# A change to a kernel

A Trainium2 kernel in raw Bass. Each change is traced through the code before it is run; then its result is given, and at the end why.

## The inputs

From the reference program:

~~~python
D_MODEL = 1024
BATCH = 1
SEQ = 256
DEPTH = 2
CHUNK = 64
HEAD_DIM = 64
QBLOCK = 128
ROPE_THETA = 10000.0
EPS = 1e-6
NEG = -1e30
A_HEADS = 8
IDX_HEADS = 4
IDX_DIM = 64
IDX_TOPK_MAX = 256
B_HEADS = 8
B_PAST_CHUNKS = 8
B_REL_CLIP = 256
C_HEADS = 8
D_HEADS = 8
D_KV_HEADS = 2
D_GROUP = D_HEADS // D_KV_HEADS
D_WINDOW = 128
D_WINDOW_CHUNKS = -(-D_WINDOW // CHUNK)
D_FF = 2816
CONV_WIDTH = 3
N_EVEN = (DEPTH + 1) // 2
N_ODD = DEPTH // 2
EVEN_SPLITS = (A_HEADS * HEAD_DIM, A_HEADS * HEAD_DIM, A_HEADS * HEAD_DIM,
               IDX_HEADS * IDX_DIM, IDX_DIM, IDX_HEADS,
               B_HEADS * HEAD_DIM, B_HEADS * HEAD_DIM, B_HEADS * HEAD_DIM)
ODD_SPLITS = (C_HEADS * HEAD_DIM, C_HEADS * HEAD_DIM, C_HEADS * HEAD_DIM, C_HEADS,
              D_HEADS * HEAD_DIM, D_KV_HEADS * HEAD_DIM, D_KV_HEADS * HEAD_DIM)
EVEN_IN = sum(EVEN_SPLITS)
ODD_IN = sum(ODD_SPLITS)
EVEN_OUT = (A_HEADS + B_HEADS) * HEAD_DIM
DEPTH_2 = 1
CONV_CH = D_MODEL
CONV_K = 31
def setup_inputs(seed=0):
    out = dict(first_inputs(seed))
    for name, value in second_inputs(seed + 1).items():
        if name != "x":
            out[name + "_2"] = value
    return out
def setup_inputs(seed=0):
    import zlib
    import numpy as np
    out = dict(_drawn_inputs(seed))
    spreads = {}
    factors = {'sinks': 8.0,
     'conv_dw_b_2': 8.0,
     'conv_ln_g_2': 3.172,
     'conv_ln_b_2': 26.839,
     'delta_norm_g_2': 3.784,
     'g_pl_2': 23.722,
     'g_pl_proj_2': 9.739,
     'g_ffn_2': 2.715}
    for name, (base, spread) in spreads.items():
        noise = np.random.default_rng([zlib.crc32(name.encode()), seed]).standard_normal(out[name].shape)
        drawn = base * np.exp(spread * noise) if base else spread * noise
        out[name] = jnp.asarray(drawn.astype(out[name].dtype))
    for name, factor in factors.items():
        out[name] = (out[name] * factor).astype(out[name].dtype)
    return out
~~~

## The kernel

This version passes the check below. Parts that the changes do not touch are left out, as marked.

~~~python
from contextlib import ExitStack
import numpy as np
import concourse.bass as bass
from concourse import mybir
ALU = mybir.AluOpType
ACT = mybir.ActivationFunctionType
AX = mybir.AxisListType
F32 = mybir.dt.float32
F32R = mybir.dt.float32r
P = 128
TOK = 256
TT = TOK // P
D = 1024
KT = D // P
HD = 64
FF = 2816
FT = FF // P
EPS = 1e-6
SLOT = 2048
RAW = 3
RING = 3
AHEAD = RING - 1
MASKED = -8e30
TAKEN = -3e38
def stream_plan():
    plan = []
    def rows_major(key, weight, pieces):
        for half in range(2):
            plan.append(("columns", key, weight, pieces, half))
    def pair(key, weight, a, b):
        plan.append(("pair", key, weight, a, b))
    def down(key, weight, tiles):
        for i in range(tiles // 2):
            plan.append(("down", (key, i), weight, i))
    def out(key, weight):
        for g in range(4):
            plan.append(("down", (key, OUT_SLOT[g]), weight, OUT_SLOT[g]))
    for key, a, n in EVEN_BLOCKS:
        rows_major(("even", key), ("even_w_in", 0), [(a, n)])
    out("even_out", ("even_w_out", 0))
    for layer in range(2):
        if layer == 1:
            for key, pieces in ODD_BLOCKS:
                rows_major(("odd", key), ("odd_w_in", 0), pieces)
            out("odd_out", ("odd_w_out", 0))
        for j in range(FT):
            pair((f"up{layer}", j), ("ffn_w_up", layer), j * P, FF + j * P)
        down(f"down{layer}", ("ffn_w_down", layer), FT)
    plan.append(("narrow", "ab", ("w_in_2", 0), 6144, 32))
    for round_ in ROUNDS:
        for key, weight, a, b in round_:
            pair(key, (weight, 0), a, b)
    for i in range(KT // 2):
        pair(("delta_out", i), ("w_delta_out_2", 0), 2 * i * P, (2 * i + 1) * P)
    down("mix_out", ("w_o_2", 0), KT)
    for j in range(FT):
        pair(("up2", j), ("w_gate_up_2", 0), j * P, FF + j * P)
    down("down2", ("w_down_2", 0), FT)
    down("pl_proj", ("w_pl_proj_2", 0), 2)
    for b in GATE_ORDER:
        rows_major(("gate", b), ("w_pl_gate_2", 0), [(b * 512, 512)])
    return plan
def rounds():
    glu = [(("glu", j), "w_in_2", j * P, 1024 + j * P) for j in range(KT)]
    gates = [(("gates", j), "w_in_2", 6176 + j * P, 7200 + j * P) for j in range(KT)]
    z = [(("z", j), "w_in_2", 5120 + 2 * j * P, 5120 + (2 * j + 1) * P) for j in range(KT // 2)]
    out = [(("conv_out", i), "w_conv_out_2", 2 * i * P, (2 * i + 1) * P) for i in range(KT // 2)]
    other = [glu[0:2], [z[0]] + glu[2:4], [glu[4], z[1]], [z[2], glu[5], z[3]], [glu[6], gates[0]],
             [glu[7]] + gates[1:2], gates[2:3], gates[3:5]]
    made = []
    for r in range(HEADS):
        slots = [(("qk", r), "w_in_2", 2048 + r * P, 3072 + r * P)]
        if r % 2 == 0:
            slots.append((("v", r // 2), "w_in_2", 4096 + r * P, 4096 + (r + 1) * P))
        made.append(slots + other[r])
    return made + [gates[5:8], out]
OUT_SLOT = (2, 3, 0, 1)
GATE_ORDER = (1, 0)
GATE_UNITS = [(1, 0, None), (1, 1, None), (0, 0, None), (0, 1, 0), (0, 1, 1)]
HEADS = 8
LEVELS = [2, 4, 8, 16, 32, 64]
TICKS = 8
STEPS_FIRST = {1: 0, 2: 1, 3: 2}
STEPS_SECOND = {3: 3, 4: 4, 5: 5, 6: 6}
# ... lines 85 to 92 stand in the diff
               ("qa", 0, 512), ("ka", 512, 512), ("va", 1024, 512)]
ODD_BLOCKS = [("kvf", [(2056, 256), (1536, 8)]), ("qd", [(1544, 512)]), ("qc", [(0, 512)]),
              ("kc", [(512, 512)]), ("vc", [(1024, 512)])]
def pack_stream(inputs):
    plan = stream_plan()
    out = np.zeros((len(plan), P, SLOT), np.float32)
    for n, (kind, _, (name, i), *args) in enumerate(plan):
        w = inputs[name][i]
        if kind == "columns":
            pieces, half = args
            view = out[n].reshape(P, 4, 512)
            at = 0
            for a, c in pieces:
                view[:, :, at:at + c] = w[half * 512:(half + 1) * 512, a:a + c].reshape(4, P, c).transpose(1, 0, 2)
                at += c
        elif kind == "pair":
            view = out[n].reshape(P, KT, 2, P)
            for m, a in enumerate(args):
                view[:, :, m, :] = w[:, a:a + P].reshape(KT, P, P).transpose(1, 0, 2)
        elif kind == "narrow":
            a, c = args
            out[n].reshape(P, KT, 256)[:, :, 0:c] = w[:, a:a + c].reshape(KT, P, c).transpose(1, 0, 2)
        elif kind == "down":
            view = out[n].reshape(P, 2, D)
            view[:] = w[args[0] * 256:args[0] * 256 + 256].reshape(2, P, D).transpose(1, 0, 2)
    return out
class Packer:
    def __init__(self):
        self.at, self.parts, self.n = {}, [], 0
    def add(self, name, a):
        a = np.ascontiguousarray(a, np.float32).reshape(P, -1)
        self.at[name] = (self.n, a.shape[1])
        self.n += a.shape[1]
        self.parts.append(a)
    def packed(self):
        return np.concatenate(self.parts, 1), self.at
def constants_1():
    c = Packer()
    p = np.arange(P)[:, None]
    s = np.arange(TOK)[None, :]
    causal, window = [], []
    for t in range(TT):
        w = P * (t + 1)
        q = t * P + p
        causal.append(np.where(s[:, :w] <= q, 0.0, MASKED))
        near = q // 64 - s[:, :w] // 64
        window.append(np.where((near >= 0) & (near <= 2), 0.0, MASKED))
    c.add("causal", np.concatenate(causal, 1))
    c.add("window", np.concatenate(window, 1))
    c.add("upto", np.stack([(t * P + p <= s) for t in range(TT)], 1))
    half = np.arange(0, HD, 2, dtype=np.float32)
    inv = (np.float32(1.0) / (np.float32(10000.0) ** (half / np.float32(HD)))).astype(np.float32)
    ang = (np.arange(TOK, dtype=np.float32)[:, None] * inv[None]).astype(np.float32).astype(np.float64)
    cos, sin = np.cos(ang), np.sin(ang)
    tiled = lambda a: a.reshape(TT, P, HD).transpose(1, 0, 2)
    c.add("cos", tiled(np.concatenate([cos, cos], 1)))
    c.add("sin", tiled(np.concatenate([-sin, sin], 1)))
    return c.packed()
def constants_2():
    c = Packer()
    k = np.arange(P)[:, None]
    m = np.arange(P)[None, :]
    both = lambda forward, backward: np.stack([forward, backward], 1).astype(np.float32)
    c.add("cum", both(k <= m, k >= m))
    c.add("tail", both(k > m, k < m))
    c.add("off", np.where(both(k <= m, k >= m) > 0, 0.0, -1e30))
    for b in [1] + LEVELS:
        joined = (k // (2 * b) == m // (2 * b)) & (k // b != m // b)
        above, below = joined & (k < m), joined & (k > m)
        c.add(f"one_minus_join{b}", (k == m)[:, None, :] - (both(above, below) if b == 1 else both(below, above)))
    c.add("mean", np.full((P, 1), 1.0 / D))
    return c.packed()
def pack_params_1(inputs):
    c = Packer()
    for layer in range(2):
        c.add(f"conv_w{layer}", inputs["ffn_conv_w"][layer].reshape(3, 2 * FT, P).transpose(2, 0, 1))
        c.add(f"conv_b{layer}", inputs["ffn_conv_b"][layer].reshape(2 * FT, P).T)
    return c.packed()
def pack_params_2(inputs):
    c = Packer()
    c.add("taps5", inputs["qkv_conv_w_2"][0].reshape(5, 3 * HEADS, P).transpose(2, 0, 1))
# ... lines 174 to 198 left out
    def at(self, key=0):
        return self.sem, self.counted[key] if self.counted else 1
EVENTS = {
# ... lines 202 to 282 left out
    "qk_ratio_made": "q k times ratio, h",
# ... lines 284 to 316 left out
    "conv_rstd": "sum of all channel tiles; reciprocal deviation",
# ... lines 318 to 338 left out
LAYERS = [("even", [(key, n) for key, _, n in EVEN_BLOCKS]),
          ("odd", [(key, sum(c for _, c in pieces)) for key, pieces in ODD_BLOCKS])]
ROTATED = {"idx", "qa", "ka", "kvf", "qd"}
TURNED = {"idx": 3, "qa": 4, "ka": 4, "qb": 4, "kb": 4, "kvf": 2, "qd": 4, "qc": 4, "kc": 4}
def positions(blocks, tail):
    return [("proj", b, i) for b in range(len(blocks)) for i in range(4)] \
        + [("out", g, sub) if g is not None else None for g, sub in tail]
FIRST_PARTS = {"even": (0, 2, 3, 1), "odd": (1, 2, 3, 0)}
def out_order(layer, g):
    return (0, 1, 2, 3) if g else FIRST_PARTS[layer]
TAILS = {layer: [(g, sub) for g in range(4) for sub in out_order(layer, g)] for layer in ("even", "odd")}
POSITIONS = {layer: positions(blocks, TAILS[layer]) for layer, blocks in LAYERS}
FIRST_STEP = {"even": 4 * 3 + 3, "odd": 4 * 2 + 3}
NOTHING = ("none", 0)
POOL_HEADS = 8
def heads(a, b):
    return [("head", e) for e in range(a, b)]
STEPS = {"even": heads(0, 8) + [NOTHING] * 4 + heads(8, 16), "odd": heads(0, 16)}
def step_at(layer, s):
    return STEPS[layer][s] if 0 <= s < len(STEPS[layer]) else NOTHING
def head_at(layer, s):
    what, e = step_at(layer, s)
    return e if what == "head" else None
def logit_bank(layer, s):
    return 4 + sum(1 for step in STEPS[layer][:s] if step != NOTHING) % 2
def bank_before(layer, s):
    used = [step for step in STEPS[layer][:s] if step != NOTHING]
    return used[-2] if len(used) >= 2 else NOTHING
def pair_at(layer, s):
    e = head_at(layer, s)
    return e // 2 if e is not None and e % 2 else None
def mixed_tile(p):
    return 2 * OUT_SLOT[p // 2] + p % 2
def head_of(layer, e):
    return ("BA" if layer == "even" else "DC")[e // 8], e % 8
BLOCK_OF = {"B": ("qb", "kb", "vb"), "A": ("qa", "ka", "va"), "D": ("qd", "kvf", "kvf"), "C": ("qc", "kc", "vc")}
TURNS = {"even": {("proj", 1, 3): (0, 0), ("proj", 2, 0): (0, 1), ("proj", 2, 1): (1, 0), ("proj", 2, 2): (1, 1),
                  ("proj", 3, 1): (2, 0), ("proj", 3, 2): (2, 1), ("proj", 5, 1): (4, 0), ("proj", 5, 2): (4, 1),
                  ("proj", 6, 1): (5, 0), ("proj", 6, 2): (5, 1)},
         "odd": {("proj", b + 1, 1 + t): (b, t) for b in range(4) for t in range(TT)}}
SPINS = {0: (2, 3, 0), 1: (8, 2, 0), 2: (0, 0, 4), 3: (8, 2, 0), 5: (0, 0, 2), 6: (0, 4, 0), 7: (0, 0, 0)}
SPIN_BANK = {1: 7, 3: 7}
LEAD = RING
EARLY = 2
SPIN_BANK[5] = 2
AB_SPINS = (6, 2)
END_SPINS = (5, 8)
TURN_ORDER = {layer: list(turns.values()) for layer, turns in TURNS.items()}
INDEX_AT = {("proj", 2, 1): (0, 1), ("proj", 2, 2): (2, 3), ("proj", 2, 3): (4, 5), ("proj", 3, 0): (6, 7)}
FORGET_ROWS_AT = ("proj", 1, 3)
FORGET_SPLIT_AT = ("proj", 2, 0)
FORGET_AT = {("proj", 2, 1): range(0, 4), ("proj", 2, 2): range(4, 8)}
TOP_AT = {("proj", 3, 1): 1, ("proj", 3, 2): 2, ("proj", 4, 0): 1, ("proj", 4, 1): 1, ("proj", 4, 2): 1,
          ("proj", 5, 1): 1, ("proj", 5, 2): 1}
NORMS = len(GAINS) - 1
MIX_SLOTS = [("ab", -1, 0)] + [(slot[0], r, 2 * i) for r, slots in enumerate(ROUNDS) for i, slot in enumerate(slots)] \
    + [(("delta_out", i), len(ROUNDS), 0) for i in range(KT // 2)]
ORDINAL = {key: n for n, (key, _, _) in enumerate(MIX_SLOTS)}
READ_BY_ACT = {"gates"}
CONST1_AT, CONST2_AT = constants_1()[1], constants_2()[1]
CONVS = [key for key, _, _ in MIX_SLOTS if key[0] in ("qk", "v")]
ORDINAL_OF_CONV = {key: n for n, key in enumerate(CONVS)}
def slot_at(r, i):
    return ROUNDS[r][i // 2][0] if i // 2 < len(ROUNDS[r]) else None
def finished_slot(r, i):
    if i % 2 or r + i == 0:
        return None
    return slot_at(r, i - 1) if i else slot_at(r - 1, TICKS - 1)
def tanh_order():
    order = []
    for r in range(len(ROUNDS)):
        for i in range(TICKS):
            key = finished_slot(r, i)
            if key and key[0] in ("glu", "z"):
                order.append(key)
            if r < HEADS and i == 3:
                order.append(("conv", ("qk", r)))
            if r < HEADS and r % 2 == 0 and i == 5:
                order.append(("conv", ("v", r // 2)))
    return ({name: n % 2 for n, name in enumerate(order)},
# ... lines 419 to 425 stand in the diff
    for tick in range(TICKS * 8):
        for _ in range(TAP_COUNT[tick // TICKS % 2][tick % TICKS]):
            if todo and ready[todo[0][0]] < tick:
                ticks.setdefault(tick, []).append(todo.pop(0))
    assert not todo
    return ticks
TAPS = tap_schedule()
TAPS_END = {j: tick for tick, taps in TAPS.items() for j, k in taps if k == 30}
def build(nc, dram, counted, stop=None):
    plan = stream_plan()
    const1_at, const2_at = CONST1_AT, CONST2_AT
    param1_at, param2_at = PARAM1_AT, PARAM2_AT
    slot_of = {}
    for n, entry in enumerate(plan):
        slot_of[(entry[1], entry[4]) if entry[0] == "columns" else entry[1]] = n
    ctx = ExitStack()
    with ctx:
        S = {name: Event(ctx.enter_context(nc.semaphore(name)), counted.get(name)) for name in EVENTS}
        ident_loaded, consts_loaded, params_loaded, rows_loaded, bias_loaded, gain_loaded, consts2_loaded, \
            params2_loaded, p_loaded, stored = [ctx.enter_context(nc.semaphore(name)) for name in (
                "ident_loaded", "consts_loaded", "params_loaded", "rows_loaded", "bias_loaded", "gain_loaded",
                "consts2_loaded", "params2_loaded", "p_loaded", "stored")]
        gain_0_loaded, gain_5_loaded = [ctx.enter_context(nc.semaphore(f"gain_{k}_loaded")) for k in (0, 5)]
        x_loaded = [ctx.enter_context(nc.semaphore(f"x_loaded{t}")) for t in range(TT)]
        weights_loaded = [ctx.enter_context(nc.semaphore(f"weights_loaded{i}")) for i in range(RAW)]
        dve_step, pool_step = [ctx.enter_context(nc.semaphore(name)) for name in ("dve_step", "pool_step")]
        def sb(name, shape, dt=F32, where=ctx):
            return where.enter_context(nc.sbuf_tensor(name, shape, dt))
        raw = sb("raw", [P, RAW, SLOT])
        whi = sb("whi", [P, RING, SLOT], F32R)
        wlo = sb("wlo", [P, RING, SLOT], F32R)
        x = sb("x", [P, TT, D + 1])
        xn = sb("xn", [P, TT, D + 1])
        halves = sb("halves", [P, 2, KT * TOK + 64], F32R)
        xhi, xlo = [halves[:, m, 0:KT * TOK].rearrange("p (k c) -> p k c", k=KT) for m in range(2)]
        zhi, zlo = [halves[:, m, 48:48 + KT * TOK].rearrange("p (k c) -> p k c", k=KT) for m in range(2)]
        gain = sb("gain", [P, D])
        ident = sb("ident", [P, P])[:, :]
        rows = sb("rows", [P, dram["rows"].shape[1]])
        sumsq = sb("sumsq", [P, TT])
        rstd = sb("rstd", [P, TT])
        sumsq_5 = sb("sumsq_5", [P, TT])
        rstd_5 = sb("rstd_5", [P, TT])
        half_power = sb("half_power", [P, 4])
        pick_row = sb("pick_row", [P, 56], F32R)
        ones = sb("ones", [P, 8])
        first = ExitStack()
        cst1 = sb("cst1", [P, dram["consts1"].shape[1]], F32, first)
        par1 = sb("par1", [P, dram["params1"].shape[1]], F32, first)
        with ExitStack() as area:
            sb("space0", [P, 56], F32, area)
            hhi = sb("hhi", [P, FT, TOK], F32R, area)
            hlo = sb("hlo", [P, FT, TOK], F32R, area)
            cv = sb("cv", [P, 2, 2, TOK], F32, area)
            sg = sb("sg", [P, 2, TOK], F32, area)
            hf = sb("hf", [P, 2, TOK], F32, area)
            junk_4 = sb("junk_4", [P, D + 1], F32, area)
        with ExitStack() as area:
            temp = sb("temp", [P, 2, TT, 512], F32, area)
            rope_a = sb("rope_a", [P, 512], F32, area)
            rope_b = sb("rope_b", [P, 512], F32, area)
            v0 = sb("v0", [P, TT, 512], F32, area)
            v1 = sb("v1", [P, TT, 512], F32, area)
            fm = sb("fm", [P, 4, 4, TOK], F32, area)
            fmi = sb("fmi", [P, 3, TOK], F32, area)
            bias = sb("bias", [P, 8, 384], F32, area)
            picked = sb("picked", [P, TT, TOK], F32, area)
            score = sb("score", [P, TT, TOK], F32, area)
            rel = sb("rel", [P, 2, TOK], F32, area)
            prob = sb("prob", [P, 3, 3 * P], F32, area)
            probT = sb("probT", [P, 4, 3 * P], F32, area)
            sb("space2", [P, 56], F32, area)
            mhi = sb("mhi", [P, KT, TOK], F32R, area)
            mlo = sb("mlo", [P, KT, TOK], F32R, area)
            ks = sb("ks", [P, 3, TT, 64], F32, area)
            key_mean = sb("key_mean", [P, TT], F32, area)
            key_var = sb("key_var", [P, TT], F32, area)
            key_rstd = sb("key_rstd", [P, TT], F32, area)
            index_w = sb("index_w", [P, TT, 4], F32, area)
            top8 = sb("top8", [P, 8], F32, area)
# ... lines 506 to 576 left out
        ps = ctx.enter_context(nc.psum_tensor("ps", [P, 8, 512], F32))
# ... lines 578 to 676 left out
        def channel_tile(key, m):
            return m * HEADS + key[1] if key[0] == "qk" else 2 * HEADS + 2 * key[1] + m
# ... lines 679 to 700 left out
        def _(pool):
# ... lines 702 to 782 left out
            def prepare(h, i):
                if h >= HEADS:
# ... lines 785 to 809 left out
            def finish(h, i):
                if not 0 <= h < HEADS:
# ... lines 812 to 854 left out
        def _(pe):
# ... lines 856 to 1111 left out
            def prepare(h, i):
                if h >= HEADS:
                    return
                if i == 3:
                    c = ORDINAL_OF_CONV[("qk", h)]
                    pe.wait_ge(*S["conv_gated"].at(("qk", h)))
                    if h:
                        pe.wait_ge(*S["qk_ratio_made"].at(h - 1))
# ... lines 1120 to 1153 left out
            def query_products(h):
                if h >= HEADS:
# ... lines 1156 to 1192 left out
                    if h:
                        pe.wait_ge(*S["solution_sum"].at(h - 1))
                    for y in range(4):
                        last = nc.tensor.matmul(ps[:, 5, y * P:(y + 1) * P], by[:, y, :], turned[:, y, :], start=True, stop=True)
                    last.then_inc(*S["joined"].one((h, i, 5)))
                elif i < last_join - 1:
                    for y in range(4):
                        last = nc.tensor.matmul(ps[:, 4 + y // 2, y % 2 * TOK:(y % 2 + 1) * TOK], by[:, y, :],
                                                inv_t[:, h % 2:3:2 - h % 2, y, :], start=True, stop=True)
                        if y % 2:
                            last.then_inc(*S["joined"].one((h, i, 4 + y // 2)))
                else:
                    for y in range(4):
                        last = nc.tensor.matmul(ps[:, 5, y * P:(y + 1) * P], by[:, y, :], inv_t[:, h % 2, y, :],
                                                start=True, stop=True)
                    last.then_inc(*S["joined"].one((h, i, 5)))
            def level_first(h, i):
                if not 0 <= h < HEADS:
                    return
                if i in STEPS_FIRST:
                    level_step(h, STEPS_FIRST[i])
                if i == 7:
                    if h == HEADS - 1:
                        spin(END_SPINS[0], 7)
                    pe.wait_ge(*S["inverse_done"].at(h))
                    for y in range(4):
                        last = nc.tensor.matmul(ps[:, 4, y * P:(y + 1) * P], upper[:, h % 2, y, :], inv[:, y, :].bitcast(F32),
                                                start=True, stop=True)
                    last.then_inc(*S["check_product"].one(h))
            def level_second(h, i):
                if not 0 <= h < HEADS:
                    return
                if i == 0:
                    level_turn(h)
                if i in STEPS_SECOND:
                    level_step(h, STEPS_SECOND[i])
                if i == 7:
                    if h == HEADS - 1:
                        spin(END_SPINS[1], 7)
                    pe.wait_ge(*S["residual"].at(h))
                    pe.wait_ge(*S["inverse_t"].at((h, 7)))
                    for y in range(4):
                        last = nc.tensor.matmul(ps[:, 5, y * P:(y + 1) * P], prod[:, 1, y, :], inv_t[:, h % 2, y, :],
                                                start=True, stop=True)
                    last.then_inc(*S["correction"].one(h))
            def chain_first(h, i):
                if not 0 <= h < HEADS:
                    return
                if i == 0:
                    pe.wait_ge(*S["solution_sum"].at(h))
                    if h:
                        pe.wait_ge(*S["o_final"].at((h - 1, TT - 1)))
                    for r in range(2):
                        last = nc.tensor.matmul(ps[:, 6, r * P:(r + 1) * P], solved[:, first_tile(r), :], v_tok[:, h % 4, r, :],
                                                start=True, stop=True)
                    last.then_inc(*S["first_solved"].one(h))
                if i == 1:
                    pe.wait_ge(*S["rest_made"].at(h))
                    for r in range(2):
                        last = nc.tensor.matmul(ps[:, 6, (1 - r) * P:(2 - r) * P], solved[:, second_tile(r), :], rest[:, 1 - r, :],
                                                start=True, stop=True)
                    last.then_inc(*S["second_solved"].one(h))
            def chain_second(h, i):
                if not 0 <= h < HEADS:
                    return
                if i == 0:
                    pe.wait_ge(*S["first_values"].at((h, 1)))
                    for r in range(2):
                        last = nc.tensor.matmul(ps[:, 6, (1 - r) * P:(2 - r) * P], cross[:, h % 2, r, :],
                                                values[:, first_tile(r), :], start=True, stop=True)
                    last.then_inc(*S["crossed"].one(h))
                if i == 1:
                    pe.wait_ge(*S["second_values"].at((h, 1)))
                    for t in range(TT):
                        out = ps[:, 6, TOK + t * P:TOK + (t + 1) * P]
                        r = 1 - t
                        nc.tensor.matmul(out, qk_cross[:, h % 2, r, :], values[:, first_tile(r), :], start=True, stop=False)
                        nc.tensor.matmul(out, qk_ratio[:, h % 2, t, :], values[:, t, :], start=False, stop=False)
                        last = nc.tensor.matmul(out, qk_ratio[:, h % 2, 2 + t, :], values[:, 2 + t, :], start=False, stop=True)
                    last.then_inc(*S["o_product"].one(h))
# ... lines 1273 to 1278 stand in the diff
                    for q in range(4):
                        pe.wait_ge(*S["conv_centered"].at(("pair", q)))
                        nc.tensor.matmul(ps[:, 2, TOK:2 * TOK], C("mean").broadcast_to([P, P]), tanh[:, q % 2, 0:TOK],
                                         start=(q == 0), stop=(q == 3)).then_inc(*S["conv_square_used"].one(q))
                if i == 2:
                    pe.wait_ge(*S["conv_rstd"].at())
                    for t in range(TT):
                        last = nc.tensor.matmul(ps[:, 2, t * P:(t + 1) * P], conv_rsd[:, t:t + 1].broadcast_to([P, P]), ident,
                                                start=True, stop=True)
                    last.then_inc(*S["conv_mean"].one("rstd"))
            def turn_o(t):
                pe.wait_ge(*S["o_final"].at((HEADS - 1, t)))
                for half in range(2):
                    for i in range(4):
                        last = nc.tensor.transpose(ps[:, 4 + 2 * t + half, i * P:(i + 1) * P],
                                                   xn[:, t, (4 * half + i) * P:(4 * half + i + 1) * P], ident)
                    last.then_inc(*S["norm_turned"].one(("o", t, half)))
            def early(li, norm, j, t, halves=(0, 1)):
                n = slot_of[(f"up{li}", j)]
                if t == 0:
                    wait_low(pe, n)
                wh = used(whi, n).rearrange("p (k c) -> p k c", k=KT)
                wl = used(wlo, n).rearrange("p (k c) -> p k c", k=KT)
                for half in halves:
                    if j == 0:
                        wait_split(norm, t, (half,))
                    for kt in range(4 * half, 4 * half + 4):
                        last = three(ps[:, j, t * TOK:(t + 1) * TOK], xhi[:, kt, t * P:(t + 1) * P], xlo[:, kt, t * P:(t + 1) * P],
                                     wh[:, kt, :], wl[:, kt, :], kt == 0, kt == KT - 1)
                if t:
                    last.then_inc(*S["weights_used"].one(n))
            def turn_early(li, j):
                pe.wait_ge(*S["early_copied"].at((li, j)))
                for m in range(2):
                    for t in range(TT):
                        a = j * 512 + t * TOK + m * P
                        last = nc.tensor.transpose(ps[:, up_bank(j), m * TOK + t * P:m * TOK + (t + 1) * P], xn[:, 0, a:a + P], ident)
                last.then_inc(*S["early_turned"].one((li, j)))
            def up(li, norm):
                turn_norm(norm, 0)
                early(li, norm, 0, 0)
                if li == 2:
                    spin(4, 3)
                early(li, norm, 1, 0, (0,))
                turn_norm(norm, 1)
                early(li, norm, 1, 0, (1,))
                early(li, norm, 0, 1)
                early(li, norm, 1, 1)
                turn_early(li, 0)
                for j in range(EARLY, FT):
                    n = slot_of[(f"up{li}", j)]
                    wait_low(pe, n)
                    if j >= 4:
                        pe.wait_ge(*(S["hidden"].at((li, j - 4)) if li == 2 else S["taps_done"].at((li, j - 4, 1))))
                    wh = used(whi, n).rearrange("p (k m c) -> p k m c", k=KT, m=2)
                    wl = used(wlo, n).rearrange("p (k m c) -> p k m c", k=KT, m=2)
                    for m in range(2):
                        for kt in range(KT):
                            last = three(ps[:, up_bank(j), m * TOK:(m + 1) * TOK], wh[:, kt, m, :], wl[:, kt, m, :],
                                         xhi[:, kt, :], xlo[:, kt, :], kt == 0, kt == KT - 1)
                        if j == EARLY and m == 0:
                            turn_early(li, 1)
                    last.then_inc(*S["weights_used"].one(n))
            spread_gain()
            pe.wait_ge(ident_loaded, 16)
            turn_norm(0, 0)
            turn_norm(0, 1, (0,))
            for li, (layer, blocks) in enumerate(LAYERS):
                for at, place in enumerate(POSITIONS[layer]):
                    if place:
                        what, a, i = place
                        if what == "proj":
                            if (layer, a) == ("odd", 0) and i % 2 == 0:
                                turn_norm(2, i // 2)
                            project(layer, blocks, a, i, 2 * li)
                            if (layer, a, i) == ("even", 0, 0):
                                turn_norm(0, 1, (1,))
                        else:
                            out_part(layer, blocks, a, i)
                    if place in TURNS[layer]:
# ... lines 1359 to 1426 left out
        def _(act):
# ... lines 1428 to 1609 left out
            def evacuate(key):
# ... lines 1611 to 1613 left out
                if key[0] in ("qk", "v"):
                    c = ORDINAL_OF_CONV[key]
                    for m in range(2):
# ... lines 1617 to 1619 left out
                        act.activation(conv[:, c % 2, m, :], src[:, m * TOK:(m + 1) * TOK], ACT.Copy,
                                       scale=par_at("taps5", 2 * 3 * HEADS + channel_tile(key, m)))\
# ... lines 1622 to 1641 left out
            def prepare(h, i):
                if h >= HEADS:
                    return
                if i == 3:
# ... lines 1646 to 1648 left out
                    for y in range(4):
                        if y == 0 and h:
                            act.wait_ge(*S["qk_ratio_made"].at(h - 1))
# ... lines 1652 to 1671 left out
                if i == 6:
                    if h:
                        act.wait_ge(*S["qk_ratio_made"].at(h - 1))
# ... lines 1675 to 1705 left out
            def level(h, i):
                if not 0 <= h < HEADS:
# ... lines 1708 to 1713 left out
            def level_late(h, i):
                if not 0 <= h < HEADS:
# ... lines 1716 to 1722 left out
            def chain(h, i):
                if not 0 <= h < HEADS:
# ... lines 1725 to 1738 left out
            def finish(h, i):
                if not 0 <= h < HEADS:
# ... lines 1741 to 1810 left out
            for r in range(len(ROUNDS)):
                for i in range(TICKS):
# ... lines 1813 to 1819 left out
                    if r < HEADS and i == 3:
                        conv_tanh(("qk", r))
                    if r < HEADS and r % 2 == 0 and i == 5:
# ... lines 1823 to 1877 left out
        def _(dve):
# ... lines 1879 to 2202 left out
            def evacuate(key, part):
# ... lines 2204 to 2207 left out
                if key[0] in ("qk", "v"):
                    c = ORDINAL_OF_CONV[key]
                    for k in ((0, 1), (3, 4))[part]:
                        d = k - 2
                        for m in range(2):
# ... lines 2213 to 2217 left out
                            ins = dve.scalar_tensor_tensor(conv[:, c % 2, m, to], src[:, m * TOK:(m + 1) * TOK][:, of],
                                                           par_at("taps5", k * 3 * HEADS + channel_tile(key, m)),
# ... lines 2220 to 2281 left out
            def prepare(h, i):
                if h >= HEADS:
# ... lines 2284 to 2298 left out
            def query_ratio(h):
                if h >= HEADS:
# ... lines 2301 to 2305 left out
                dve.tensor_tensor(qk_cross[:, h % 2, :, :], ps[:, 2, P:3 * P].rearrange("p (r c) -> p r c", r=2),
                                  cross_ratio[:, :, :], ALU.mult).then_inc(*S["qk_ratio_made"].one(h))
# ... lines 2308 to 2314 left out
            def level_first(h, i):
                if not 0 <= h < HEADS:
                    return
                if i in JOINS_FIRST:
                    joins(h, JOINS_FIRST[i])
# ... lines 2320 to 2323 left out
            def level_second(h, i):
                if not 0 <= h < HEADS:
                    return
                if i in JOINS_SECOND:
                    joins(h, JOINS_SECOND[i])
# ... lines 2329 to 2335 left out
            def chain(h, i):
                if not 0 <= h < HEADS:
# ... lines 2338 to 2342 left out
            def finish(h, i):
                if not 0 <= h < HEADS:
# ... lines 2345 to 2443 left out
            for r in range(len(ROUNDS)):
                for i in range(TICKS):
# ... lines 2446 to 2456 left out
                    if r < HEADS and i == 3:
                        conv_gate(("qk", r))
                    if r < HEADS and r % 2 == 0 and i == 5:
# ... lines 2460 to 2551 left out
~~~

## The check

Each version is built for the chip and then run in the instruction-level simulator with its race detector on. The run must end, and the outputs must be finite and agree with the reference within bounds. A version can fail by a data race, a semaphore race, a deadlock, NaN or inf, wrong values, a read of memory that it has not written, or a refusal by the build. The simulator fills memory that was never written with NaN and refuses most reads of bytes that still belong to an earlier tile.

## Change 1, to the kernel above

~~~diff
--- before.py
+++ after.py
@@ -85,8 +85,8 @@
 COPIES_FIRST = {3: 2}
 COPIES_LATE = {1: 0, 2: 1, 3: 3, 4: 4, 5: 5, 6: 6}
 TURN_O_AT = {4: 0, 5: 1}
-JOINS_FIRST = {3: 3, 4: 4, 5: 5, 6: 6}
-JOINS_SECOND = {1: 1, 2: 2}
+JOINS_FIRST = {3: 3, 4: 4, 6: 6}
+JOINS_SECOND = {1: 1, 2: 2, 4: 5}
 PRODUCT_BANK = (3, 3, 3, 3, 6, 6)
 ROUNDS = rounds()
 EVEN_BLOCKS = [("idx", 1536, 324), ("qb", 1860, 512), ("kb", 2372, 512), ("vb", 2884, 512),
@@ -419,7 +419,7 @@
             {name: order[n - 2] if n >= 2 else None for n, name in enumerate(order)},
             {n % 2: name for n, name in enumerate(order)})
 TANH_OF, TANH_BEFORE, LAST_TANH = tanh_order()
-TAP_COUNT = ([8, 6, 0, 5, 0, 3, 7, 4], [8, 6, 0, 5, 3, 4, 6, 3])
+TAP_COUNT = ([5, 8, 2, 5, 2, 4, 7, 1], [5, 8, 2, 6, 4, 5, 6, 1])
 def tap_schedule():
     ready = {key[1]: r * TICKS + tick + 1 for key, r, tick in MIX_SLOTS if key[0] == "glu"}
     ticks, todo = {}, [(j, k) for j in range(KT) for k in range(31)]
@@ -1273,6 +1273,7 @@
             def conv_norm(i):
                 if i == 0:
                     pe.wait_ge(*S["conv_rstd"].at("sum"))
+                    pe.wait_ge(*S["qk_ratio_made"].at(HEADS - 1))
                     nc.tensor.matmul(ps[:, 2, 0:TOK], C("mean").broadcast_to([P, P]), conv_sum[:, :], start=True, stop=True)\
                         .then_inc(*S["conv_mean"].one())
                 if i == 1:
~~~

### Trace

1. The diff, in order.
- `JOINS_FIRST` loses `5: 5`, and `JOINS_SECOND` gains `4: 5`. DVE `joins(h, 5)` moves from `level_first` at tick 5 to `level_second` at tick 4.
- `TAP_COUNT` changes both eight-entry lists, so `TAPS` and `TAPS_END` change.
- `conv_norm(0)` on PE gains a wait on `qk_ratio_made` for head 7, ahead of the bank 2 matmul.

2. Joins: is one lost, doubled or swapped? Before, ticks 1 to 6 gave 1 (second), 2 (second), 3, 4, 5, 6 (all first). After, they give 1 second, 2 second, 3 first, 4 first, then 5 in tick 4 second, then 6 in tick 6 first. Each appears once per head. The sequence 1..6 is kept if first precedes second within a tick, which the PE tables need as well: `STEPS_FIRST` has 3:2 and `STEPS_SECOND` has 3:3. Increment order per head is therefore unchanged.

3. Does the earlier join 5 wait on something PE issues later? The PE steps are 0, 1, 2 at ticks 1, 2, 3 first, and 3, 4, 5, 6 at ticks 3 to 6 second.
- If join n prepares step n, join 5 now precedes step 5 (tick 5 second) by more than before, and any operand reuse points at step 4 or earlier, issued by tick 4 second.
- If join n consumes step n-1, step 4 is issued in tick 4 second, the same position.
- Neither reading needs a later PE step.
- A cycle would need PE to wait, before step 4, on DVE work issued after `level_second` in tick 4. The body of `joins`, the rest of `level_step` and the call order inside the tick are left out, so no such wait is shown.

4. Taps: does `assert not todo` hold? There are 8 * 31 = 248 taps. By `MIX_SLOTS`, glu 0..7 get ready values 5, 7, 13, 15, 21, 29, 37, 43, and a tap needs `ready < tick`.
- New sums are 34 and 37. Round 0 admits only ticks 6 and 7: 7 + 1 = 8 taps.
- The running totals after rounds 1 to 6 are 45, 79, 116, 150, 187, 221.
- Round 7 needs 27: 5, 8, 2, 6, 4 reach 246 at tick 60, and tick 61 takes the last two.
- No tile stalls: j=2 starts in tick 18 (ready 13), j=4 in tick 33 (ready 21), j=6 in tick 47 (ready 37), and j=7 in tick 54 (ready 43).
The list empties, so the assertion holds.

5. Where do tiles end? The old cumulative counts put the ends at ticks 12, 19, 25, 33, 40, 48, 56, 63. The new ones are 12, 19, 26, 33, 40, 46, 54, 61. Tile 2 is one tick later, and tiles 5, 6 and 7 are two ticks earlier. The consumers of `TAPS_END` are in left-out lines. Tap order by (j, k) is unchanged, so keyed counts stay in the same order. Tile 7 is ready at 43 and its first tap is at 54, so no tap precedes its input.

6. Does the earlier end expose bank 2? `conv_norm(0)` writes `ps[:, 2, 0:TOK]`, columns 0 to 255. DVE's `query_ratio` reads `ps[:, 2, P:3 * P]`, columns 128 to 383, and then increments `qk_ratio_made` with `.one(h)`. The Trainium skill's PSUM page says accesses by two engines to one bank and quadrant must be kept apart. With the last tap at 61, the conv sum may finish before head 7's ratio read. The added `pe.wait_ge(*S["qk_ratio_made"].at(HEADS - 1))` orders that printed read before the write.

7. Can the new wait hang? `at(key)` returns `self.counted[key]`. Key 7 is made, since `query_ratio` runs for every h below `HEADS`. The wait sits on PE beside the sum wait. Head 7's ratio needs PE's `query_products(7)`; `conv_norm(0)` follows all taps, whose end is tick 61. The call sites are left out. `conv_norm` being queued ahead of `query_products(7)` is a hanging case, and nothing printed puts it there. The wait is a monotone threshold on an event that PE already waits on through `at(h - 1)`, so it brings no new kind of wait.

8. Values: the same 31 taps accumulate in the same order per tile, and the joins keep their order. Neither arithmetic nor shapes change, and no tensor is added.

9. The riskiest new access is the conv-mean matmul into bank 2 beside the ratio read; the added wait closes it. The remaining exposure is join 5 and the tap events in left-out code. The forecast is a pass.

Verdict before the run: it passes the check (chance of passing: 75 in 100).

### Result

The version passed the check. It also gave the right result on a Trainium2 chip.

## Why change 1 passed

A near version failed with a data race:

~~~text
PsumBankConflict: PSUM bank conflict (core 0): PE WRITE(ps) and the earlier DVE READ(ps) both use PSUM bank 2, partitions 0-31, and nothing orders them: the earlier instruction is DVE instruction #1300 and engine PE is only synchronized with DVE instructions through #1297.
Prior Instruction I-14914 : DVE TensorTensor out=[dt.float32@qk_cross_set+256:[[512, 128], [1, 256]]] in=[dt.float32@ps_set+1152:[[4096, 128], [1, 256]], dt.float32@cross_ratio_set:[[256, 128], [1, 256]]] op=AluOpType.mult  update:S[qk_ratio_made]++1
[cut]
~~~

From that version to this one:

~~~diff
--- before.py
+++ after.py
@@ -1274,4 +1274,5 @@
                 if i == 0:
                     pe.wait_ge(*S["conv_rstd"].at("sum"))
+                    pe.wait_ge(*S["qk_ratio_made"].at(HEADS - 1))
                     nc.tensor.matmul(ps[:, 2, 0:TOK], C("mean").broadcast_to([P, P]), conv_sum[:, :], start=True, stop=True)\
                         .then_inc(*S["conv_mean"].one())
~~~

The place most easily broken is PSUM bank 2. `conv_norm(0)` on PE writes `ps[:, 2, 0:TOK]`, columns 0 to 255, while DVE's ratio code reads `ps[:, 2, P:3 * P]`, columns 128 to 383, into `qk_cross` and then increments `qk_ratio_made`. The wait on `conv_rstd` "sum" alone does not order that read.

The near version differs only by the missing line `pe.wait_ge(*S["qk_ratio_made"].at(HEADS - 1))`. Its message names a PE write against a DVE TensorTensor that reads `ps_set+1152`, which is 2 * 512 + 128, that is bank 2 from column 128, and that updates `qk_ratio_made`. Its output offset, `qk_cross_set+256`, is the `h % 2 = 1` half, which fits head 7. PE was synchronized with DVE only through #1297; the read is #1300. With the wait, PE cannot start the matmul before that read has completed.

The rule comes from the message and from the PSUM skill page: two engines on one bank and quadrant must be ordered. The columns also overlap here. What made the order vanish is likely the retimed taps or joins: the new counts end the last tap at tick 61 instead of 63. No run isolates either.

The trace in hindsight. Step 6 decided it: it found the bank 2 overlap and the wait that closes it, which is the pair in the message. Step 4's totals hold: 248 taps, 8 in round 0, running totals 45 to 221, the last two at tick 61. Step 4 is false in "j=2 starts in tick 18": only 60 taps are placed by the end of tick 18, and tile 2's first tap is the 63rd, so it falls in tick 19, where tile 1 ends. Its ready value is 13, so no stall follows and the assertion still holds. Step 5's end ticks also hold.

Step 7's "`conv_norm(0)` follows all taps, whose end is tick 61" is no proof that the wait cannot hang, since the call site is left out; the pass settles that the wait does not hang. Step 3 rested on left-out bodies of `joins` and `level_step`; the pass settles that the earlier join 5 neither hangs nor races in the simulator, and the chip run gave the right result. Step 5's unseen `TAPS_END` consumers are settled likewise.

To carry over. When a retiming brings work on one engine earlier, check every PSUM bank it writes for another engine's last read of that bank, and find the semaphore wait that orders the two rather than relying on the old schedule.
